# A change to a kernel

A Trainium2 kernel in raw Bass. Each change is traced through the code before it is run; then its result is given, and at the end why.

## The inputs

From the reference program:

~~~python
D_MODEL = 1024
BATCH = 1
SEQ = 512
DEPTH = 1
HEAD_DIM = 64
A_HEADS = 8
DIL_PATTERNS = ((128, 1), (512, 4), (2048, 16))
DIL_BLOCK = 128
B_HEADS = 8
B_KV_HEADS = 2
B_GROUP = B_HEADS // B_KV_HEADS
CMP_LEN = 32
CMP_STRIDE = 16
CMP_HIDDEN = 128
SEL_BLOCK = 64
SEL_TOPN = 16
SEL_Q_CHUNK = 64
CMP_OVERLAP = (1.0, 2.0, 2.0, 2.0, 1.0)
WIN_LEN = 512
WIN_BLOCK = 128
N_BRANCH = 3
REL_BUCKETS = 32
REL_MAX_DIST = 2048
N_HEADS_TOTAL = A_HEADS + B_HEADS
FFN_HIDDEN = ((-(-8 * D_MODEL // 3)) + 255) // 256 * 256
RMS_EPS = 1e-6
A_WIDTH = A_HEADS * HEAD_DIM
B_WIDTH = B_HEADS * HEAD_DIM
KV_WIDTH = B_KV_HEADS * HEAD_DIM
GATE_WIDTH = B_HEADS * N_BRANCH
IN_SPLITS = (A_WIDTH, A_WIDTH, A_WIDTH, B_WIDTH, KV_WIDTH, KV_WIDTH, KV_WIDTH, KV_WIDTH, KV_WIDTH, KV_WIDTH, GATE_WIDTH)
IN_WIDTH = sum(IN_SPLITS)
SCALE = HEAD_DIM ** -0.5
DEPTH_2 = 2
GRID_W = 64
CTX_LEN = 256
AXIS_DIM = HEAD_DIM // 2
ROPE_THETA = 10000.0
EPS = 1e-6
Q_BLOCK = 128
N_MOD = 6
GLA_HEADS = 4
def setup_inputs(seed=0):
    out = dict(first_inputs(seed))
    for name, value in second_inputs(seed + 1).items():
        if name != "x":
            out[name + "_2"] = value
    return out
def setup_inputs(seed=0):
    import zlib
    import numpy as np
    out = dict(_drawn_inputs(seed))
    spreads = {}
    factors = {'norm1_g': 4.904,
     'rel_bias': 3.523,
     'cmp_k_b1': 8.0,
     'cmp_v_b1': 5.941,
     'norm2_g': 3.127,
     'norm_mix_2': 5.705,
     'norm_ffn_2': 3.452,
     'gla_gate_b_2': 4.685,
     'gla_out_norm_2': 8.0,
     'att_q_norm_2': 8.0,
     'att_k_norm_2': 8.0,
     'swa_sink_2': 8.0,
     'swa_q_norm_2': 8.0,
     'swa_k_norm_2': 8.0,
     'router_group_b_2': 7.654,
     'router_expert_b_2': 7.583}
    for name, (base, spread) in spreads.items():
        noise = np.random.default_rng([zlib.crc32(name.encode()), seed]).standard_normal(out[name].shape)
        drawn = base * np.exp(spread * noise) if base else spread * noise
        out[name] = jnp.asarray(drawn.astype(out[name].dtype))
    for name, factor in factors.items():
        out[name] = (out[name] * factor).astype(out[name].dtype)
    return out
~~~

## The kernel

This version passes the check below. Parts that the changes do not touch are left out, as marked.

~~~python
from contextlib import ExitStack
import itertools
import numpy as np
import concourse.bass as bass
from concourse import mybir
F32 = mybir.dt.float32
U8, U32, I32 = mybir.dt.uint8, mybir.dt.uint32, mybir.dt.int32
ALU = mybir.AluOpType
ACT = mybir.ActivationFunctionType
AXX = mybir.AxisListType.X
P = 128
D = 1024
DK = D // P
SEQ, CTX = 512, 256
ST, CT = SEQ // P, CTX // P
# ... lines 16 to 89 left out
        self.sem, self.total = sem, 0
    def reserve(self, n):
        base = self.total
        self.total += n
        return base
class Chain:
    def __init__(self, eng, sem):
        self.eng, self.sem, self.n = eng, sem, 0
    def step(self, ins):
        ins.then_inc(self.sem, 1)
        self.n += 1
# ... lines 101 to 212 left out
        self.norm = norm(done) if callable(norm) else norm and TileNorm(k, norm, done, 0 if n == 8 else 4, inside=True)
        self.stores = callable(norm)
        self.begun, self.between, self.after = 0, None, None
# ... lines 216 to 293 left out
class DownBySeven(Stage):
# ... lines 295 to 297 left out
    ADDS = *((p, i, row) for p, rows in (("P1", "hl"), ("P5", "hl"), ("P6", "hl"), ("P4", "l"), ("P7", "l"), ("P2", "h")) for i in range(2)
             for row in rows), ("P3", 0, "h"), ("P3", 1, "h")
# ... lines 300 to 317 left out
        self.norm = norm(self.tile_done)
# ... lines 319 to 387 left out
    def vector(self, dve, ch):
# ... lines 389 to 392 left out
        def add(p, i, row):
            at, (n0, n1) = self.ADDS.index((p, i, row)), self.COLUMNS[p, row]
            if at:
                dve.wait_ge(k.partials_added.sem, self.added + at)
            x = k.X[:, i + (2 if row == "h" else 0), 512 * n0:512 * n1].rearrange("p (a n) -> p a n", n=512)
# ... lines 398 to 457 left out
class OutBySeven(Stage):
    SUMS = "S1", "S2", "S4", "T1", "T2", "S3", "T3", "T4"
    ADDS = *(("P1", i, row) for i in range(2) for row in "lh"), *(("P2", i, "l") for i in range(2)), *(("P3", i, "l") for i in range(2)), \
        *((p, i, row) for p in ("P6", "P5") for i in range(2) for row in "lh"), *((p, i, "h") for p in ("P7", "P4") for i in range(2))
# ... lines 462 to 476 left out
        self.norm = TileNorm(k, norm, self.tile_done, 0, inside=True)
        self.between, self.after = None, None
# ... lines 479 to 531 left out
    def vector(self, dve, ch):
# ... lines 533 to 537 left out
        def add(p, i, row):
            at, (n0, n1) = self.ADDS.index((p, i, row)), self.COLUMNS[p, row]
# ... lines 540 to 542 left out
            x = k.X[:, i + (2 if row == "h" else 0), 512 * n0:512 * n1].rearrange("p (a n) -> p a n", n=512)
# ... lines 544 to 582 left out
def copy(eng, name, out, src, scale=None):
    if name == "act":
        return eng.activation(out, src, ACT.Copy, scale=1.0 if scale is None else scale)
# ... lines 586 to 588 left out
class Norm(Stage):
    def __init__(self, k, sets, banks=8):
# ... lines 591 to 597 left out
        self.hn = k.norm_rows.reserve(len(self.tiles))
    def scalar(self, act, ch):
        k = self.k
        for i, t in enumerate(self.tiles):
            act.activation(k.HN[:, t, :], k.X[:, t, :], ACT.Square,
# ... lines 603 to 607 left out
    def vector(self, dve, ch):
# ... lines 609 to 611 left out
        dve.tensor_scalar(k.ss2[:, t0:t1], k.ss[:, t0:t1], 1.0 / D, EPS, ALU.mult, ALU.add).then_inc(k.norm_mean.sem, 1)
# ... lines 613 to 615 left out
        for i, t in enumerate(self.tiles):
            dve.tensor_scalar(k.HN[:, t, :], k.X[:, t, :], k.rstd[:, t:t + 1], None, ALU.mult).then_inc(k.norm_rows.sem, 1)
        self._take(dve, "dve")
    def tensor(self, pe):
        k = self.k
        for u, (i, c) in enumerate(self.units):
            ts = self.sets[i][0]
            if c == 0:
                pe.wait_ge(k.norm_rows.sem, self.hn + self.tiles.index(ts[-1]) + 1)
# ... lines 625 to 628 left out
    def _take(self, eng, name):
        k = self.k
        for u, (i, c) in enumerate(self.units):
            if self.banks.owners[u] != name:
                continue
            ts, gain, shift = self.sets[i]
# ... lines 635 to 637 left out
            if name == "act":
                ins = eng.activation(out, src, ACT.Identity, scale=gain(c), bias=shift(c) if shift else 0.0)
            elif shift:
                ins = eng.tensor_scalar(out, src, gain(c), shift(c), ALU.mult, ALU.add)
            else:
                ins = eng.tensor_scalar(out, src, gain(c), None, ALU.mult)
# ... lines 644 to 648 left out
class TileNorm(Stage):
    def __init__(self, k, sets, ready, first, hn=None, inside=False):
# ... lines 651 to 653 left out
        self.hn = k.HN if hn is None else hn
# ... lines 655 to 668 left out
    def square(self, act, i):
        k, t = self.k, self.tiles[i]
        self.ready(act, i)
        act.activation(self.hn[:, t, :], k.X[:, t, :], ACT.Square, accum_out=k.ss[:, t:t + 1]).then_inc(k.norm_squares.sem, 1)
        act.wait_ge(k.norm_squares.sem, self.squares + i + 1)
        act.activation(k.ss2[:, t:t + 1], k.ss[:, t:t + 1], ACT.Sqrt, scale=1.0 / D, bias=k.eps).then_inc(k.norm_roots.sem, 1)
    def tile(self, dve, ch, i):
# ... lines 676 to 679 left out
        dve.tensor_scalar(self.hn[:, t, :], k.X[:, t, :], k.rstd[:, t:t + 1], None, ALU.mult).then_inc(k.norm_rows.sem, 1)
# ... lines 681 to 689 left out
    def turn(self, pe, p):
        k = self.k
        pe.wait_ge(k.norm_rows.sem, self.rows + 2 * p + 2)
        for u in range(4 * p, 4 * p + 4):
            i, t, c = self.units[u]
            self.banks.may_fill(pe, u)
            for j in range(4):
                at = (c + j // 2) * P
                last = pe.transpose(self.banks.bank(u)[:, j * P:(j + 1) * P], self.hn[:, t + j % 2, at:at + P], k.ident[:, :])
            self.banks.filled(last)
    def take(self, eng, name, p):
        k = self.k
        for u in range(4 * p, 4 * p + 4):
            i, t, c = self.units[u]
            if self.banks.owners[u] != name:
                continue
            _, gain, shift = self.sets[i]
            self.banks.await_full(eng, u)
            for j in range(2):
                out, src = k.HT[:, c + j, t * P:(t + 2) * P], self.banks.bank(u)[:, 2 * P * j:2 * P * (j + 1)]
                if name == "act":
                    ins = eng.activation(out, src, ACT.Identity, scale=gain(c + j), bias=shift(c + j) if shift else 0.0)
                elif shift:
                    ins = eng.tensor_scalar(out, src, gain(c + j), shift(c + j), ALU.mult, ALU.add)
                else:
                    ins = eng.tensor_scalar(out, src, gain(c + j), None, ALU.mult)
                if j:
                    self.banks.take(u, ins)
class SoloNorm(TileNorm):
    def __init__(self, k, sets, ready, first):
        Stage.__init__(self, k)
        self.ready, self.hn = ready, k.HN
        self.tiles = [t for ts, _, _ in sets for t in ts]
        self.scales = [(gain, shift) for ts, gain, shift in sets for _ in ts]
        n = len(self.tiles)
        self.banks = Banks(k, alternate(2 * n), first, 4, lane=2)
        self.squares, self.roots, self.rows = k.norm_squares.reserve(n), k.norm_roots.reserve(n), k.norm_rows.reserve(n)
    def turn(self, pe, i):
        k, t = self.k, self.tiles[i]
        pe.wait_ge(k.norm_rows.sem, self.rows + i + 1)
        for u in (2 * i, 2 * i + 1):
            self.banks.may_fill(pe, u)
            for j in range(4):
                at = (u % 2 * 4 + j) * P
                last = pe.transpose(self.banks.bank(u)[:, j * P:(j + 1) * P], self.hn[:, t, at:at + P], k.ident[:, :])
            self.banks.filled(last)
    def take(self, eng, name, i):
        k, t = self.k, self.tiles[i]
        gain, shift = self.scales[i]
        for u in (2 * i, 2 * i + 1):
            if self.banks.owners[u] != name:
                continue
            self.banks.await_full(eng, u)
            for j in range(4):
                c = u % 2 * 4 + j
                out, src = k.HT[:, c, t * P:(t + 1) * P], self.banks.bank(u)[:, j * P:(j + 1) * P]
                if name == "act":
                    ins = eng.activation(out, src, ACT.Identity, scale=gain(c), bias=shift(c))
                else:
                    ins = eng.tensor_scalar(out, src, gain(c), shift(c), ALU.mult, ALU.add)
            self.banks.take(u, ins)
    def taken(self, pe, i):
        self.banks.taken(pe, 2 * i)
        self.banks.taken(pe, 2 * i + 1)
class RowAndTileNorm:
# ... lines 755 to 761 stand in the diff
            else:
                eng.wait_ge(k.row_normed.sem, self.rows + i - 1)
        self.norm = TileNorm(k, sets, ready, 0, hn, inside=True)
        self.behind, self.pairs = {1: [0], 2: [1]}, self.norm.pairs
        self.ctx_landed = ctx_landed
    def scalar(self, act, ch):
        k = self.k
        for i in range(2):
            self.norm.square(act, i)
        for i in range(ST):
            self.done(act, i)
            act.activation(self.hn[:, i, :], k.X[:, i, :], ACT.Square, accum_out=k.ss[:, i:i + 1]).then_inc(k.row_squares.sem, 1)
# ... lines 774 to 779 stand in the diff
            self.norm.take(act, "act", p)
    def tile(self, dve, ch, i):
        k = self.k
        if i == 0:
            self.norm.tile(dve, ch, 0)
            self.norm.tile(dve, ch, 1)
        dve.wait_ge(k.row_roots.sem, self.roots + i + 1)
        ch.step(dve.reciprocal(k.rstd[:, i:i + 1], k.ss2[:, i:i + 1]))
        ch.wait()
        dve.scalar_tensor_tensor(k.X[:, i, :], k.X[:, i, :], k.rstd[:, i:i + 1], self.gain, ALU.mult,
                                 ALU.mult).then_inc(k.row_normed.sem, 1)
        dve.wait_ge(k.row_normed.sem, self.rows + i + 1)
        self.norm.tile(dve, ch, i + 2)
    def take(self, eng, name, p):
        self.norm.take(eng, name, p)
    def vector(self, dve, ch):
        self.norm.vector(dve, ch)
    def turn(self, pe, p):
        self.norm.turn(pe, p)
    def tensor(self, pe):
        self.norm.tensor(pe)
    def gpsimd(self, pool):
        k = self.k
        pool.dma_start(self.away[:, ST:NT, :], k.X[:, ST:NT, :]).then_inc(k.small_landed.sem, 16)
        for i in range(ST):
            pool.wait_ge(k.row_normed.sem, self.rows + i + 1)
# ... lines 806 to 814 stand in the diff
        self.units = units
        self.banks = Banks(k, alternate(len(units)))
    def tensor(self, pe):
        for u, (src, rows, tiles, dst, scale) in enumerate(self.units):
            self.banks.may_fill(pe, u)
            for j, t in enumerate(tiles):
                last = pe.transpose(self.banks.bank(u)[0:rows, j * P:(j + 1) * P], src(t), self.k.ident[:, :])
            self.banks.filled(last)
    def _take(self, eng, name):
        for u, (src, rows, tiles, dst, scale) in enumerate(self.units):
            if self.banks.owners[u] == name:
                self.banks.await_full(eng, u)
                self.banks.take(u, copy(eng, name, dst, self.banks.bank(u)[0:rows, 0:len(tiles) * P], scale))
    def vector(self, dve, ch):
        self._take(dve, "dve")
    def scalar(self, act, ch):
        preload(act, self.k, ACT.Exp)
        self._take(act, "act")
class PairAttention(Stage):
    def __init__(self, k, packs, width, probs, off_t, sbufs, tbanks, recips, loads=None, side=None, before=0):
        super().__init__(k)
        self.before, self.then = before, None
        self.packs, self.loads, self.sbufs, self.side, self.recips = packs, loads or [], sbufs, side, recips
        self.Pb = probs
        self.PT = k.T[:, off_t:off_t + 4 * width].rearrange("p (b h n) -> p b h n", b=2, h=2)
        self.units = [(pi, ui, u) for pi, pk in enumerate(packs) for ui, u in enumerate(pk["units"])]
        self.ends = {}
        for n, (pi, ui, u) in enumerate(self.units):
            self.ends[pi] = n
        owners, self.chunks, self.rb = [], [[] for _ in self.units], {}
        turn = 0
        for i in range(len(self.units) + 3):
            j = i - 1
            if 0 <= j < len(self.units):
                u = self.units[j][2]
                nb = len(u["values"])
                if nb > 4 and u["n"] == width:
                    pieces = [(g // nb, g % nb, min(4, 2 * nb - g)) for g in range(0, 2 * nb, 4)]
                else:
                    pieces = [(h, b0, bn) for h in range(2) for b0, bn in self.pieces(u)]
                for h, b0, bn in pieces:
                    self.chunks[j].append((len(owners), h, b0, bn))
                    owners.append("act" if turn % 2 else "dve")
                    turn += 1
            j = i - 2
            if 0 <= j < len(self.units) and self.ends[self.units[j][0]] == j:
                self.rb[self.units[j][0]] = len(owners)
                owners.append("dve")
        self.wide, self.width = width > 512, width
        self.t = Banks(k, owners, 3 if self.wide else 2, tbanks)
        n, m = len(self.units), len(packs)
        self.s_full = k.scores_full.reserve(2 * n)
        spills = [self.wide and u["n"] > 512 for _, _, u in self.units]
        self.spills = [sum(spills[:i + 1]) for i in range(n)]
        self.spill = k.scores_spilled.reserve(sum(spills))
        self.s_top = k.scores_topped.reserve(2 * n)
        self.p_done = k.probs_done.reserve(2 * n)
        self.av = k.out_full.reserve(n)
        self.o_out = k.out_taken.reserve(m)
        self.rd = k.recips_done.reserve(m)
        self.es = k.sinks_done.reserve(2 * m if packs[0]["sink"] is not None else 0)
        self.mul = k.packs_scaled.reserve(m)
        self.add = k.packs_added.reserve(sum(not pk["first"] for pk in packs))
# ... lines 878 to 1161 left out
class Load(Stage):
    def __init__(self, k, pairs):
        super().__init__(k)
        self.pairs = pairs
        self.base = k.small_landed.reserve(16 * len(pairs))
    def gpsimd(self, pool, ch):
        for dst, src in self.pairs:
            pool.dma_start(dst, src).then_inc(self.k.small_landed.sem, 16)
        pool.wait_ge(self.k.small_landed.sem, self.base + 16 * len(self.pairs))
# ... lines 1171 to 1187 left out
class ModSums:
    ROUNDS = [(l, r) for l in range(2) for r in range(3)]
    HOOKS = 20
    def __init__(self, k, A, dram, bank, slots, acc, biases):
# ... lines 1192 to 1198 left out
        self.stored = k.mods_stored.reserve(16 * 16)
# ... lines 1200 to 1206 left out
    def gpsimd(self, pool):
        k, A = self.k, self.A
        for n in range(DK * len(self.ROUNDS)):
# ... lines 1210 to 1215 left out
            if c == DK - 1:
                if i >= 2:
                    pool.wait_ge(k.mods_added.sem, self.added + i - 1)
                for j in range(4):
                    at = 6144 * l + 2048 * r + 512 * j
                    row = bass.AP(tensor=A["mod_b_2"].tensor, offset=A["mod_b_2"].offset + at, ap=[[0, 2], [256, 2], [1, 256]])
                    pool.dma_start(self.biases[i % 2][32 * j:32 * j + 2], row).then_inc(k.mod_bias_landed.sem, 16)
# ... lines 1223 to 1241 left out
    def vector(self, dve, ch, h):
# ... lines 1243 to 1260 left out
        for i, last in enumerate(self.last):
            l, r = self.ROUNDS[i]
            if h == last + 1:
                dve.wait_ge(k.mods_full.sem, self.full + i + 1)
                dve.wait_ge(k.mod_bias_landed.sem, self.bias + 64 * (i + 1))
                if self.stores_before(i):
                    dve.wait_ge(k.mods_stored.sem, self.stored + self.stores_before(i))
# ... lines 1268 to 1290 left out
    def scalar_end(self, act):
        act.wait_ge(self.k.mods_stored.sem, self.stored + 16 * 16)
class Start(Stage):
    def __init__(self, k, x, sets, pairs):
        super().__init__(k)
        self.x, self.pairs = x, pairs
        self.small = k.small_landed.reserve(16 * len(pairs))
# ... lines 1298 to 1302 left out
        self.norm = TileNorm(k, sets, ready, 0)
    def small_landed(self, eng):
        eng.wait_ge(self.k.small_landed.sem, self.small + 16 * len(self.pairs))
    def gpsimd(self, pool, ch):
        for dst, src in self.pairs:
            pool.dma_start(dst, src).then_inc(self.k.small_landed.sem, 16)
    def scalar(self, act, ch):
        k = self.k
        for t in range(ST):
            act.dma_start(k.X[:, t, :], self.x[t * P:(t + 1) * P, :]).then_inc(k.x_landed_in[t], 16)
# ... lines 1313 to 1316 left out
        self.small_landed(act)
        for p in range(2):
            self.norm.take(act, "act", p)
    def vector(self, dve, ch):
# ... lines 1321 to 1323 left out
        self.small_landed(dve)
        for p in range(2):
            self.norm.take(dve, "dve", p)
    def tensor(self, pe):
        self.small_landed(pe)
# ... lines 1329 to 1347 left out
class BiasSpread(Stage):
    def __init__(self, k, buf, dram, spread, rows):
        super().__init__(k)
        self.buf, self.dram, self.spread, self.rows = buf, dram, spread, rows
        self.stored = k.small_landed.reserve(16)
    def gpsimd(self, pool, ch):
        self.rows.banks.taken(pool, 3)
        pool.dma_start(self.dram.rearrange("(a h) n -> h a n", a=2), self.buf).then_inc(self.k.small_landed.sem, 16)
        pool.wait_ge(self.k.small_landed.sem, self.stored + 16)
# ... lines 1357 to 1419 left out
class InProjection(Stage):
# ... lines 1421 to 1487 left out
    def vector(self, dve, ch):
        k = self.k
        for u, x in enumerate(self.units):
# ... lines 1491 to 1493 left out
            if u == self.last_of(self.READY):
                dve.wait_ge(k.small_landed.sem, self.load.base + 16 * len(self.load.pairs))
# ... lines 1496 to 1506 left out
class HeadNorm(Stage):
# ... lines 1508 to 1525 left out
    def vector_part(self, dve, ch, i, squares=None, table=None):
        k, rope = self.k, self.rope if table is None else table
        z = k.Zb(self.zw)
        for tiles, c0, heads, groups in self.parts[i:i + 1]:
# ... lines 1530 to 1545 left out
            for a, t in enumerate(tiles):
# ... lines 1547 to 1551 left out
                for hn, gain in groups if table is None else ():
                    xs = x[:, h0:h0 + hn, :]
                    ch.step(dve.tensor_tensor(xs, xs, gain.unsqueeze(1).to_broadcast((P, hn, HD)), ALU.mult))
                    h0 += hn
# ... lines 1556 to 1749 left out
        before = [self.ORDER[d].index(t) for d in range(2)]
# ... lines 1751 to 1794 left out
        ch.step(act.activation(k.gE, k.gE, ACT.Exp, scale=-1.0))
# ... lines 1796 to 1969 left out
        st = k.hstat[:, 0:NT * GH]
        ch.wait()
        dve.tensor_scalar(st, st, 1.0 / GDV, EPS, ALU.mult, ALU.add).then_inc(k.norm_mean.sem, 1)
        dve.wait_ge(k.norm_roots.sem, self.root + 1)
        ch.step(dve.reciprocal(st, st))
        for t in range(NT):
            self.lin.taken(dve, self.columns_of(3, t))
            g = z[:, t, GR:GR + 512].rearrange("p (h d) -> p h d", d=GDV)
            ch.step(dve.tensor_tensor(g, g, k.ggain[:, :].unsqueeze(1).to_broadcast((P, GH, GDV)), ALU.mult))
            ch.wait()
            for h in range(GH):
                c = slice(h * GDV, (h + 1) * GDV)
                dve.scalar_tensor_tensor(z[:, t, c], k.gO[:, t, c], k.hstat[:, t * GH + h:t * GH + h + 1], g[:, h, :],
                                         ALU.mult, ALU.mult)
    def gpsimd(self, pool, ch):
        k = self.k
        self.lin.taken(pool, 9)
        for lv in range(7):
            pool.wait_ge(k.gla_exp.sem, self.exp + lv + 1)
            L = k.gLR[lv % 2][:, 0]
            pool.tensor_tensor(L, L, k.gkT, ALU.mult).then_inc(k.gla_k.sem, 1)
        pool.wait_ge(k.gla_exp.sem, self.exp + 8)
        pool.tensor_tensor(k.gKD, k.gKD, k.gkT.unsqueeze(1).to_broadcast((P, 2, 2, NT * P)), ALU.mult).then_inc(k.gla_k.sem, 1)
class Loading(Stage):
    def __init__(self, k, pairs):
        super().__init__(k)
        self.pairs = pairs
        self.base = k.gate_rows.reserve(16 * len(pairs))
    def gpsimd(self, pool, ch):
        for dst, src in self.pairs:
            pool.dma_start(dst, src).then_inc(self.k.gate_rows.sem, 16)
    def vector(self, dve, ch):
        dve.wait_ge(self.k.gate_rows.sem, self.base + 16 * len(self.pairs))
class RowStores(Stage):
    def __init__(self, k, l, norm, gain, mods, rows_out, away):
        super().__init__(k)
        n = len(norm.tiles)
        self.norm, self.rows_out, self.away, self.l = norm, rows_out, away, l
        spare = k.Z[:, 4096:4096 + D]
        both = [(k.Z[:, 11264:11264 + D], k.Z[:, 12288:12288 + D]), (k.T[:, 6144:6144 + D], k.T[:, 7168:7168 + D])]
        self.sets = both[:len(mods)]
        self.gain, self.loads = spare, [(spare, gain)]
        for (g, shift), (shift_row, scale_row) in zip(self.sets, mods):
            self.loads += [(shift, shift_row), (g, scale_row)]
        self.landed = k.row_mods_landed.reserve(16 * len(self.loads))
        self.ready = k.row_gains_ready.reserve(len(self.sets))
        self.consts = k.small_landed.reserve(64)
        self.stored, self.spilled = k.rows_stored.reserve(16 * n), k.spilled.reserve(16 * n)
        self.n = n
    def place(self, i):
        return self.k.Z[:, 5120 + D * i:5120 + D * (i + 1)]
    def gpsimd(self, pool, ch):
        k, mo = self.k, self.k.mo
        for dst, src in self.loads:
            pool.dma_start(dst, src).then_inc(k.row_mods_landed.sem, 16)
        for dst, src in ((mo.iota, k.C["iota"]), (mo.token, k.C["token"]), (mo.before, k.C["before"]), (mo.pace, k.C["pace"][:, self.l, :])):
            pool.dma_start(dst, src).then_inc(k.small_landed.sem, 16)
        pool.wait_ge(k.row_gains_ready.sem, self.ready + len(self.sets))
        for i, t in enumerate(self.norm.tiles):
            gain, shift = self.sets[0 if t < ST else 1]
# ... lines 2030 to 2038 stand in the diff
        k = self.k
        dve.wait_ge(k.row_mods_landed.sem, self.landed + 16 * len(self.loads))
        for gain, _ in self.sets:
            dve.scalar_tensor_tensor(gain, gain, 1.0, self.gain, ALU.add, ALU.mult).then_inc(k.row_gains_ready.sem, 1)
    def await_consts(self, eng):
        eng.wait_ge(self.k.small_landed.sem, self.consts + 64)
    def await_rows(self, eng):
        eng.wait_ge(self.k.rows_stored.sem, self.stored + 16 * self.n)
    def await_spilled(self, eng):
        eng.wait_ge(self.k.spilled.sem, self.spilled + 16 * self.n)
class Router(Stage):
    def __init__(self, k, l, tiles, stores, rows_gate):
        super().__init__(k)
        self.l, self.tiles, self.stores, self.rows_gate = l, tiles, stores, rows_gate
        self.lots = [(0, len(tiles) - 2), (len(tiles) - 2, len(tiles))]
        self.banks = Banks(k, ["act", "dve", "dve"], 0 if len(tiles) == NT else 4, 4)
        self.e = k.step_done.reserve(4)
        self.gate = k.small_landed.reserve(16 * len(rows_gate))
        self.freed = k.places_free.reserve(1)
    def gpsimd(self, pool, ch):
        k = self.k
        self.stores.await_consts(pool)
        self.stores.await_spilled(pool)
        for dst, src in self.rows_gate:
            pool.dma_start(dst, src).then_inc(k.small_landed.sem, 16)
        self.stores.await_rows(pool)
    def await_gate(self, eng):
        eng.wait_ge(self.k.small_landed.sem, self.gate + 16 * len(self.rows_gate))
    def first_logits(self, pe, norm):
        for p in range(len(self.tiles) // 2 - 1):
            norm.pair_taken(pe, p)
        self.logits(pe, 0)
        keep_awake(pe, k=self.k, bank=norm.banks.first + 3, n=9)
    def logits(self, pe, u):
        k, (a, b) = self.k, self.lots[u]
        for x in range(2):
            for j in range(4):
                c = 2 * j + x
                at = (self.l * DK + c) * 20
                last = pe.matmul(self.banks.bank(u)[32 * j:32 * j + 32, 0:(b - a) * P], k.rwflat[:, at:at + 32],
                                 k.HT[:, c, a * P:b * P], start=(x == 0), stop=(x == 1))
        self.banks.filled(last)
    def tensor(self, pe):
        k = self.k
        self.stores.norm.pair_taken(pe, len(self.tiles) // 2 - 1)
        self.logits(pe, 1)
        for u, (a, b) in enumerate(self.lots):
            self.banks.taken(pe, u)
            for i in range(a, b):
                last = pe.transpose(k.ps[:, 2 + i // 4, i % 4 * P:i % 4 * P + P], k.rT[:, i * P:(i + 1) * P], k.ident[:, :])
        self.banks.filled(last)
        pe.drain().then_inc(k.places_free.sem, 1)
        keep_awake(pe, k, 7, 16)
    def scalar(self, act, ch):
        k, n = self.k, len(self.tiles)
        preload(act, k, ACT.Exp)
        self.banks.await_full(act, 0)
        self.banks.take(0, act.activation(k.rT[:, 0:self.lots[0][1] * P],
                                                 self.banks.bank(0)[:, 0:self.lots[0][1] * P], ACT.Copy))
        for i, (to, x) in enumerate(((k.rB, k.rG), (k.rG, k.rE))):
# ... lines 2099 to 2130 left out
        ordered = order.unsqueeze(1).to_broadcast((P, n, 4))
# ... lines 2132 to 2171 left out
class Dispatch(Stage):
# ... lines 2173 to 2201 left out
    def vector(self, dve, ch):
# ... lines 2203 to 2220 left out
        do(dve.tensor_tensor(mo.late, mo.pace, mo.end, ALU.subtract))
        do(dve.tensor_scalar(mo.late, mo.late, mo.spare, None, ALU.min))
        do(dve.tensor_tensor_scan(mo.first, mo.ones[:, 0:NEXP], mo.late, 0.0, ALU.mult, ALU.max))
# ... lines 2224 to 2415 left out
        e, before = w.expert_of(pe, 0), None
# ... lines 2417 to 2579 left out
        pool.indirect_dma_start(to, None, self.rows, bass.IndirectOffsetOnAxis(ap=self.k.row_token[:, t:t + 1], axis=0)
                                ).then_inc(landed[0], 16)
# ... lines 2582 to 2589 left out
class Combine(Stage):
    def __init__(self, k, tiles, y, out, back):
# ... lines 2592 to 2595 left out
        self.stored = k.out_stored.reserve(16 * n)
# ... lines 2597 to 2608 left out
    def scalar(self, act, ch):
        k = self.k
        for i, t in enumerate(self.tiles):
            act.wait_ge(k.both_done.sem, self.done + i + 1)
            act.dma_start(self.out[t * P:(t + 1) * P, :], k.X[:, t, :]).then_inc(k.out_stored.sem, 16)
        act.wait_ge(k.out_stored.sem, self.stored + 16 * len(self.tiles))
    def vector(self, dve, ch):
        k, mo = self.k, self.k.mo
        for i, t in enumerate(self.tiles):
# ... lines 2618 to 2625 left out
            dve.tensor_tensor(k.X[:, t, :], k.X[:, t, :], acc, ALU.add).then_inc(k.both_done.sem, 1)
class CombineProject(Stage):
    BUFFERS = 4
    def __init__(self, k, y, w, gains, norm, first_load, late_loads, rope, qT, kT, scale, early, back):
# ... lines 2630 to 2633 left out
        self.norm = SoloNorm(k, norm, lambda eng, i: eng.wait_ge(k.both_done.sem, self.done + i + 1), 0)
        self.small = k.small_landed.reserve(16 * (1 + len(late_loads)))
# ... lines 2636 to 2655 left out
    def rows(self, i):
        at = 14016 - 2 * D * (self.BUFFERS - i % self.BUFFERS)
        return self.k.Z[:, at:at + 2 * D].rearrange("p (s n) -> p s n", s=2)
# ... lines 2659 to 2663 left out
    def gpsimd(self, pool, ch):
        k = self.k
        self.back.await_stored(pool)
        for i in range(NT):
            if i == self.BUFFERS:
                pool.dma_start(*self.first_load).then_inc(k.small_landed.sem, 16)
# ... lines 2670 to 2676 left out
        for dst, src in self.late_loads:
            pool.dma_start(dst, src).then_inc(k.small_landed.sem, 16)
        pool.wait_ge(k.small_landed.sem, self.small + 16 * (1 + len(self.late_loads)))
# ... lines 2680 to 2733 left out
        norm = self.norm
# ... lines 2735 to 2791 left out
        k, norm = self.k, self.norm
# ... lines 2793 to 2824 left out
    def add_rows(self, dve, ch, i):
# ... lines 2826 to 2838 left out
        dve.tensor_tensor(k.X[:, i, :], k.X[:, i, :], acc, ALU.add).then_inc(k.both_done.sem, 1)
    def make_tables(self, dve, ch):
        k, rope = self.k, self.rope
        dve.wait_ge(k.small_landed.sem, self.small + 16 * (1 + len(self.late_loads)))
        for table, gain in zip(self.tables, self.gains):
            ch.step(dve.tensor_tensor(table[:, :, 0, :], rope[:, :, 0, :], gain.unsqueeze(1).to_broadcast((P, ST, HD)), ALU.mult))
            for o in range(0, HD, 16):
                s = o ^ 16
                ch.step(dve.tensor_tensor(table[:, :, 1, o:o + 16], rope[:, :, 1, o:o + 16],
                                          gain[:, s:s + 16].unsqueeze(1).to_broadcast((P, ST, 16)), ALU.mult))
# ... lines 2849 to 2889 left out
        k, s, half, which = self.k, self.slots[u // 4], u // 2 % 2, u % 2
# ... lines 2891 to 2894 left out
    def begin(self, pe, u, norm=None):
# ... lines 2896 to 2933 left out
def two_blocks(nc, A, C, out, scratch):
    ctx = ExitStack()
    with ctx:
# ... lines 2937 to 2941 left out
        def tally(name):
            return Tally(sem(name))
# ... lines 2944 to 2947 left out
        k.X = sb("X", [P, NT, D])
# ... lines 2949 to 2992 left out
        k.HN = T[:, 0:NT * D].rearrange("p (t n) -> p t n", n=D)
# ... lines 2994 to 3005 left out
        xflat = k.X[:, :, :].rearrange("p t n -> p (t n)")
# ... lines 3007 to 3023 left out
        rowgain = k.Z[:, 0:D]
# ... lines 3025 to 3032 left out
            x = k.Z[:, at[0]:at[0] + size]
            at[0] += size
            return x.rearrange(pattern, **dims) if pattern else x
        mo.chosen = zb(2 * NT * NEXP, "p (a n e) -> p a n e", a=2, n=NT)
        mo.either, mo.rank = zb(NT * NEXP), zb(NT * NEXP, "p (n e) -> p n e", n=NT)
        mo.tmp = zb(2 * NT * NEXP, "p (a n e) -> p a n e", a=2, n=NT)
        mo.joined, mo.sums = zb(NT * NEXP), zb(NT * NEXP + 1)
        mo.iota_quad, mo.listed = zb(NEXP), zb(P)
        mo.count, mo.quarters, mo.end, mo.first, mo.last, mo.pace, mo.late = (zb(NEXP) for _ in range(7))
        mo.spare = zb(1)
        mo.at, mo.at_quad, mo.at_row = (zb(2 * NT) for _ in range(3))
        mo.weight = sb("weight", [P, 2, NT])
        mo.iota, mo.before, mo.ones, mo.token = zb(P), zb(P), zb(P), zb(NT)
        bound = quads_bound(NT * P)
        mo.both = [k.Z[:, at[0] + 2 * D * i:at[0] + 2 * D * (i + 1)].rearrange("p (s n) -> p s n", s=2) for i in range(ST)]
        mo.ended, mo.expert = zb(NEXP), zb(1)
        mo.row_hot = zb(2 * NT * P, "p (u n) -> p u n", u=2 * NT)
        mo.quad_hot = zb(4 * NT * bound, "p (u n) -> p u n", u=2 * NT)
        k.down_places = T[:, 0:DOWNS * SLOT].rearrange("p (a n) -> p a n", a=DOWNS)
        mo.wgu = k.Z[:, 0:6 * SLOT].rearrange("p (q j n) -> p q j n", q=3, j=2)
        wd1, wd3 = wide[:, 2 * PLACES * SLOT:(2 * PLACES + 1) * SLOT], xflat[:, 0:SLOT]
        mo.wd = [[wd1[:, 0:1024], wd1[:, 1024:SLOT]], [T[:, 10240:11264], k.Z[:, 12288:13312]], [wd3[:, 0:1024], wd3[:, 1024:SLOT]]]
        mo.wd_first, mo.wd_last = wd1, wd3
        mo.rowgate, mo.ysb, mo.xT, mo.xg = k.X[:, 2, :], k.X[:, 3, :], k.X[:, 4, :].rearrange("p (c n) -> p c n", c=DK), k.X[:, 5, :]
        mo.tail = [k.Z[:, SLOT * q:SLOT * q + SLOT] for q in range(3)]
        mo.silu, mo.hid = k.Z[:, 13312:13568], k.Z[:, 13568:13824]
        mo.hidT = k.gw[:, 0, :].rearrange("p (c n) -> p c n", c=2)
        k.landed = [sem(f"weights_landed_{i}") for i in range(SLOTS)]
        k.weights_used = sem("weights_used")
        k.stage_done = sem("stage_done")
        k.bias_spread = sem("bias_spread")
        k.step_done, k.small_landed = tally("step_done"), tally("small_landed")
        k.x_landed_in = [sem(f"x_tile_landed_{t}") for t in range(ST)]
        k.norm_squares, k.norm_mean = tally("norm_squares"), tally("norm_mean")
        k.row_squares, k.row_roots, k.row_normed = tally("row_squares"), tally("row_roots"), tally("row_normed")
        k.norm_roots, k.norm_rows = tally("norm_roots"), tally("norm_rows")
        k.scores_full, k.scores_topped, k.probs_done = tally("scores_full"), tally("scores_topped"), tally("probs_done")
        k.recips_done, k.sinks_done = tally("reciprocals_done"), tally("sinks_done")
        k.packs_scaled, k.packs_added = tally("packs_scaled"), tally("packs_added")
        k.out_full, k.out_taken = tally("out_full"), tally("out_taken")
        k.bias_landed = [tally(f"bias_landed_{q}") for q in range(2)]
        k.bias_used, k.gates_done = tally("bias_used"), tally("gates_done")
        k.gla_gates, k.gla_logs, k.gate_rows = tally("gla_gates"), tally("gla_logs"), tally("gate_rows_landed")
        k.gla_heads = tally("gla_heads")
        k.gla_diff, k.gla_exp, k.gla_k, k.gla_qk = tally("gla_diff"), tally("gla_exp"), tally("gla_k"), tally("gla_qk")
        k.rows_stored, k.lists_ready = tally("rows_stored"), tally("lists_ready")
        k.gu_landed = [tally(f"gate_up_landed_{i}") for i in range(PLACES)]
        k.down_landed = [tally(f"down_landed_{i}") for i in range(DOWNS)]
        k.gate_copied, k.up_copied, k.down_copied = ({n: tally(f"{w}_copied_by_{n}") for n in ("scalar", "vector")}
                                                     for w in ("first_rows", "last_rows", "down"))
        k.places_free = tally("places_free")
        k.tiles_back, k.late_tiles_back, k.gates_landed = tally("tiles_back"), tally("late_tiles_back"), tally("gates_landed")
        k.spilled = tally("tiles_spilled")
        k.row_mods_landed, k.row_gains_ready, k.tokens_ready = tally("row_mods_landed"), tally("row_gains_ready"), tally("row_tokens_ready")
        k.moe_sems = {n: tally("moe_" + n) for n in ("x_transposed", "x_out_act", "x_out_dve", "gu_half", "gu_full", "silu_ready", "hid_ready",
                                                     "hid_transposed", "hid_out", "y_full", "y_out_act", "y_out_dve")}
        k.x_landed, k.second_landed = tally("rows_landed"), tally("second_rows_landed")
        k.token_landed = [tally(f"token_rows_landed_{i}") for i in range(NT)]
        k.y_stored = tally("y_stored")
        k.out_stored = tally("out_stored")
# ... lines 3093 to 3098 stand in the diff
        k.mod_bias_landed, k.mods_used = tally("mod_bias_landed"), tally("mods_used")
        k.mods_full, k.mods_added, k.mods_turned, k.mods_taken, k.mods_stored = (
            tally("mods_" + n) for n in ("full", "added", "turned", "taken", "stored"))
        k.lanes = [(tally(f"psum_full_{i}"), {"act": tally(f"psum_taken_by_scalar_{i}"), "dve": tally(f"psum_taken_by_vector_{i}")})
                   for i in range(3)]
        k.psum_full = k.lanes[0][0]
        dve_order, act_order, pool_order = sem("vector_order"), sem("scalar_order"), sem("gpsimd_order")
        k.rg = Ring(k)
        stages = []
        add = stages.append
        def bc(ap, n, off=0, parts=P):
            return bass.AP(tensor=ap.tensor, offset=ap.offset + off, ap=[[0, parts], [1, n]])
        table = T[0:33, 10752:10768]
        hot = T[0:33, 9472:9472 + 2 * ROW].rearrange("p (a n) -> p a n", a=2)
        first = [(k.ident[:, :], C["ident"]), (k.gains[:, :, :], A["gains"]), (table, A["table"]), (hot, C["hot"]), (k.cc[:, :, :], A["cc"])]
        pairs = [(k.cmpmask[:, :, :], C["cmpmask"]), (k.cmpvalid[:, :], C["cmpvalid"]),
                 (k.maskf, C["glamask"]),
                 (k.gateb[:, :], A["gateb"]), (k.b1[:, :], A["b1"]), (k.posT[:, :], A["posT"]),
                 (k.ggain[:, :], bc(A["gla_out_norm_2"], GDV)), (k.sink[:, :], bc(A["swa_sink_2"], SWA_HEADS)),
                 (k.w2[:, 0, :], A["cmp_k_w2"][0]), (k.w2[:, 1, :], A["cmp_v_w2"][0]), *[(k.gw[32 * j:32 * j + 32, :, :], A["gw"]) for j in range(4)]]
        for i, n in enumerate(("att_q_norm_2", "att_k_norm_2", "swa_q_norm_2", "swa_k_norm_2")):
            pairs.append((k.hgain[:, i, :], bc(A[n], HD)))
        for l in range(2):
            pairs += [(k.rw[:, l, :, 0:4], A["router_group_w_2"][l].rearrange("(c p) n -> p c n", p=P)),
                      (k.rw[:, l, :, 4:20], A["router_expert_w_2"][l].rearrange("(c p) n -> p c n", p=P)),
                      (k.rb[:, l, 0:4], bc(A["router_group_b_2"], 4, 4 * l)),
                      (k.rb[:, l, 4:20], bc(A["router_expert_b_2"], 16, 16 * l))]
        bias_rows = T[0:8, 8192:8192 + 2 * ROW].rearrange("p (a n) -> p a n", a=2)
        seq, allt, ctxt = list(range(ST)), list(range(NT)), list(range(ST, NT))
        def cols_of(ts):
            return slice(ts[0] * P, (ts[-1] + 1) * P)
        def gain(i):
            return lambda c: k.gains[:, i, c:c + 1]
        def hT(c, t):
            return k.HT[:, c, t * P:(t + 1) * P]
        def to_z(w, off=0):
            z = k.Zb(w)
            return lambda eng, name, ch, t, c0, cn, ps: copy(eng, name, z[:, t, off + c0:off + c0 + cn], ps)
        def cols(z, c, n=P):
            return lambda t: z[:, t, c:c + n]
        def head_pair(z, c0, r):
            return cols(z, c0 + r * P)
        scale = HD ** -0.5
        begin, rows_of_bias = Start(k, A["x"][0], [(seq, gain(0), None)], first), BiasRows(k, table, hot, bias_rows)
        z = k.Zb(IN_W)
        def turned(at, dst, scale=None):
            return ("turned", at, P, dst, scale)
        def rows(at, n, mine=False):
            return ("rows", at, n, None if mine else z, at)
        blocks = [[turned(KC, rawT[:, 0, :]), turned(VC, rawT[:, 1, :]), turned(KSL, qkT[:, 12, :]), rows(VSL, P)],
                  [turned(KW, qkT[:, 13, :]), rows(VW, P + 24, True)],
                  [turned(AQ + b * P, qkT[:, b, :], scale) for b in range(4)],
                  [turned(AK + b * P, qkT[:, 4 + b, :]) for b in range(4)],
                  [rows(AV, 512)],
                  [turned(BQ + b * P, qkT[:, 8 + b, :], scale) for b in range(4)]]
        start, spread, small = ModStart(k), BiasSpread(k, bias_rows, scratch["bias"], scratch["spread"], rows_of_bias), Load(k, pairs)
        projection = InProjection(k, A["w_in"][0], blocks, small, Compress(k, A, rawT[:, 0, :], rawT[:, 1, :]),
                                  begin, rows_of_bias)
        add(Together(k, begin, start, spread, small, projection))
        def bias_of(h):
# ... lines 3159 to 3195 left out
        def residual(eng, name, ch, t, c0, cn, ps):
            x = k.X[:, t, c0:c0 + cn]
            return eng.tensor_tensor(x, ps, x, ALU.add)
        projection.early.then = OutBySeven(k, A["w_out"][0], [(seq, gain(1), None)])
        add(projection.early.then)
        wg, wu = A["w_gate"][0], A["w_up"][0]
        xctx = k.X[:, ST:NT, :].rearrange("p t n -> p (t n)")
# ... lines 3203 to 3208 left out
        projection.early.then.after = lambda pe: feed.begin(pe, 1)
# ... lines 3210 to 3218 left out
        away = scratch["away"].rearrange("(t p) n -> p t n", p=P)
        start = Load(k, [(rowgain, bc(A["norm_f_g"], D)), (k.X[:, ST:NT, :], A["ctx_2"][0].rearrange("(t p) n -> p t n", p=P))])
        rows = k.Z[:, D:7 * D].rearrange("p (t n) -> p t n", n=D)
        shrink = DownBySeven(k, hidT, A["w_down"][0], wide[:, SLOTS * SLOT:SLOTS * SLOT + 5632],
                             k.Z[:, 7 * D:7 * D + 2816].rearrange("p (c n) -> p c n", n=256),
                             lambda done: RowAndTileNorm(
                                 k, mod_sets(0, 0, True)[::-1], rowgain, rows, done, (k.small_landed, start.base + 32),
                                 away, [(evenrope, C["rope"])]))
        add(Together(k, start, shrink))
        def gated_take(gates):
            def fn(eng, name, ch, t, c0, cn, ps):
                g = gates[:, 0 if t < ST else 1, c0:c0 + cn]
                x = k.X[:, t, c0:c0 + cn]
# ... lines 3232 to 3237 left out
        def gate_loads(l, m, n, to=None):
            return [((k.gatebc if to is None else to)[:, r, :], bc(scratch["mods"], D, (l * 2 + r) * 6144 + m * D)) for r in range(n)]
        k.gate_loads, k.C = gate_loads, C
        k.expertgate = k.ring[:, 1:3, 1024:SLOT]
        def row_stores(l, projection, sets):
            mods = [[bc(scratch["mods"], D, (l * 2 + r) * 6144 + m * D) for m in (3, 4)] for r in range(sets)]
            projection.row_stores = RowStores(k, l, projection.norm, bc(A["norm_ffn_2"], D, D * l), mods, scratch["h"][l], away)
            return projection.row_stores
        def moe(l, tiles, head, combine):
            h, y = scratch["h"][l], scratch["y"][l]
            projection = head[-1]
            first, late = ([(0, 3), (4, 6)], [(3, 4)]) if l == 0 else ([(0, 2)], [(2, 4)])
# ... lines 3250 to 3252 left out
            experts = Experts(k, l, A, router, dispatch, h, y, *([(k.X[:, a:b, :], away[:, a:b, :]) for a, b in x] for x in (first, late)),
# ... lines 3254 to 3284 left out
        add(Together(k, Load(k, [(k.X[:, :, :], away)]), even))
        even.then = Linear(k, hT, DK, A["ev_w_out_2"][0], D, allt, gated_take(k.gatebc), ["dve"] * 12,
                           norm=mod_sets(0, 1, True))
        head = [Loading(k, gate_loads(0, 2, 2)), row_stores(0, even.then, 2), even.then]
        oddgate = k.Z[:, 9920:9920 + D].unsqueeze(1)
# ... lines 3290 to 3313 left out
        odd.then = Linear(k, hT, DK, A["od_w_out_2"][0], D, seq, gated_take(oddgate), ["dve"] * 8, norm=mod_sets(1, 1, False))
# ... lines 3315 to 3350 left out
def lay_out(inputs):
# ... lines 3352 to 3364 left out
    down = np.asarray(inputs["exp_w_down_2"]).reshape(2, NEXP, 1, 2, P, D)
# ... lines 3366 to 3383 left out
def build(nc, inputs):
# ... lines 3385 to 3389 left out
    out = nc.dram_tensor("out_x", (1, SEQ, D), F32, kind="ExternalOutput").ap()
    scratch = {"bias": nc.dram_tensor("bias_rows", (16, ROW), F32, kind="Internal").ap(),
               "spread": nc.dram_tensor("bias_spread", (16, P, ROW), F32, kind="Internal").ap(),
               "h": [nc.dram_tensor(f"moe_rows_{l}", (n * P, D), F32, kind="Internal").ap() for l, n in enumerate((NT, ST))],
               "y": [nc.dram_tensor(f"moe_out_{l}", (quads_bound(n * P), P, D), F32, kind="Internal").ap()
                     for l, n in enumerate((NT, ST))],
               "away": nc.dram_tensor("rows_away", (NT * P, D), F32, kind="Internal").ap(),
               "mods": nc.dram_tensor("mod_rows", (2, 2, 6144), F32, kind="Internal").ap()}
# ... lines 3398 to 3406 left out
~~~

## The check

Each version is built for the chip and then run in the instruction-level simulator with its race detector on. The run must end, and the outputs must be finite and agree with the reference within bounds. A version can fail by a data race, a semaphore race, a deadlock, NaN or inf, wrong values, a read of memory that it has not written, or a refusal by the build. The simulator fills memory that was never written with NaN and refuses most reads of bytes that still belong to an earlier tile.

## Change 1, to the kernel above

~~~diff
--- before.py
+++ after.py
@@ -755,7 +755,7 @@
     def __init__(self, k, sets, gain, hn, done, ctx_landed, away, late):
         self.k, self.gain, self.hn, self.done, self.away, self.late = k, gain, hn, done, away, late
         self.squares, self.roots, self.rows = k.row_squares.reserve(ST), k.row_roots.reserve(ST), k.row_normed.reserve(ST)
-        self.stored = k.small_landed.reserve(16 * (ST + 1 + len(late)))
+        self.stored, self.stored_last = k.small_landed.reserve(16 * (ST + len(late))), k.last_row_stored.reserve(16)
         def ready(eng, i):
             if i < 2:
                 eng.wait_ge(ctx_landed[0].sem, ctx_landed[1])
@@ -774,6 +774,8 @@
             act.wait_ge(k.row_squares.sem, self.squares + i + 1)
             act.activation(k.ss2[:, i:i + 1], k.ss[:, i:i + 1], ACT.Sqrt, scale=1.0 / D, bias=k.eps).then_inc(k.row_roots.sem, 1)
             self.norm.square(act, i + 2)
+            if i == ST - 1:
+                act.dma_start(self.away[:, i, :], k.X[:, i, :]).then_inc(k.last_row_stored.sem, 16)
             for p in self.behind.get(i, ()):
                 self.norm.take(act, "act", p)
         for p in self.norm.rest:
@@ -806,9 +808,11 @@
             if i == ST - 1:
                 for dst, src in self.late:
                     pool.dma_start(dst, src).then_inc(k.small_landed.sem, 16)
-            pool.dma_start(self.away[:, i, :], k.X[:, i, :]).then_inc(k.small_landed.sem, 16)
+            if i < ST - 1:
+                pool.dma_start(self.away[:, i, :], k.X[:, i, :]).then_inc(k.small_landed.sem, 16)
     def rows_stored(self, eng):
-        eng.wait_ge(self.k.small_landed.sem, self.stored + 16 * (ST + 1 + len(self.late)))
+        eng.wait_ge(self.k.small_landed.sem, self.stored + 16 * (ST + len(self.late)))
+        eng.wait_ge(self.k.last_row_stored.sem, self.stored_last + 16)
 class Transposes(Stage):
     def __init__(self, k, units):
         super().__init__(k)
@@ -2030,9 +2034,11 @@
             row = self.place(i)
             pool.wait_ge(k.norm_rows.sem, self.norm.rows + i + 1)
             pool.dma_start(self.away[:, t, :], k.X[:, t, :]).then_inc(k.spilled.sem, 16)
-            ch.step(pool.tensor_tensor(row, self.norm.hn[:, t, :], gain, ALU.mult))
+            for c in range(0, D, 256):
+                ch.step(pool.tensor_tensor(row[:, c:c + 256], self.norm.hn[:, t, c:c + 256], gain[:, c:c + 256], ALU.mult))
             ch.wait()
-            ch.step(pool.tensor_tensor(row, row, shift, ALU.add))
+            for c in range(0, D, 256):
+                ch.step(pool.tensor_tensor(row[:, c:c + 256], row[:, c:c + 256], shift[:, c:c + 256], ALU.add))
             ch.wait()
             pool.dma_start(self.rows_out[t * P:(t + 1) * P, :], row).then_inc(k.rows_stored.sem, 16)
     def vector(self, dve, ch):
@@ -3093,6 +3099,7 @@
         k.scores_spilled = tally("scores_spilled")
         k.head_squares, k.head_roots, k.heads_normed = tally("head_squares"), tally("head_roots"), tally("heads_normed")
         k.both_done = tally("both_done")
+        k.last_row_stored = tally("last_row_stored")
         k.sums_made, k.partials_added, k.parts_full = tally("sums_made"), tally("partials_added"), tally("product_parts_full")
         k.mods_ready = sem("mods_ready")
         k.mod_landed = [tally(f"mod_weights_landed_{i}") for i in range(3)]
~~~

### Trace

1. The diff, in order.
   - `RowAndTileNorm.__init__`: the `small_landed` reservation drops from 16·(ST+1+len(late)) to 16·(ST+len(late)), and 16 are reserved on a new tally `last_row_stored`.
   - `scalar`: after `self.norm.square(act, i + 2)` at i = 3, ScalarE issues a DMA from `k.X[:, 3, :]` to `away[:, 3, :]`, +16 on `last_row_stored`.
   - `gpsimd`: the row store is skipped at i = 3.
   - `rows_stored`: waits for the smaller count, then for the new tally.
   - `RowStores.gpsimd`: the 1024-column multiply and add each become four 256-column pieces on Pool.
   - `two_blocks`: creates `k.last_row_stored`.

2. Counts on `small_landed`. ST = 512/128 = 4 and `late` is `[(evenrope, C["rope"])]`, length 1. The old reservation is 16·6 = 96: one ctx store, four rows, one late load. The new one is 16·5 = 80. Increments issued now are the ctx store (`self.away[:, ST:NT, :]`), rows 0, 1 and 2, and the rope load, which makes five DMAs and 80. `rows_stored` waits for `self.stored + 16 * (ST + len(self.late))` = stored + 80. Reservation, increments and wait agree, so later bases on the tally stay exact. An 80 cannot be met early by this range's own increments, because no sixth increment belongs to this range.

3. Counts on `last_row_stored`. One reservation of 16, one DMA with `then_inc(..., 16)`, and a wait for `stored_last + 16`. The base is 0, as the tally is new and has no other user in the diff. A whole multiple of 16 is awaited, which is what the Trainium skill (DMA: Bandwidth & Descriptors) requires for landed data. The DMA has its own semaphore, so another issuing engine's DMA cannot fill its count.

4. Is the tally there when the constructor reads it? `k.last_row_stored = tally("last_row_stored")` stands beside `both_done`, before `stages = []`. The lambda making `RowAndTileNorm` is passed to `DownBySeven` later. The name exists. One more semaphore is allocated; the full list depends on SLOTS, PLACES and DOWNS, which are left out, and the growth is one.

5. Does ScalarE's DMA read X tile 3 only after it is final? VectorE finishes tile i with `scalar_tensor_tensor(k.X[:, i, :], ...)` and increments `row_normed`; tile 3 brings it to rows + 4. ScalarE never waits on that value by name in the new line. It calls `self.norm.square(act, 5)` first, and `TileNorm.square` begins with `self.ready(act, i)`. In `ready`, i = 5 is not below 2, so it executes `eng.wait_ge(k.row_normed.sem, self.rows + i - 1)`, that is rows + 4.
   - i = 0: square(2) waits rows + 1, no DMA.
   - i = 2: square(4) waits rows + 3, no DMA.
   - i = 3: square(5) waits rows + 4, then the DMA.
   The wait precedes the DMA on the same sequencer and names the completion of the write. The read is ordered.

6. Neighbours on ScalarE. The Square in square(5) reads `k.X[:, t, :]` and writes `hn[:, t, :]`, a slice of Z (`rows = k.Z[:, D:7 * D]`), so two reads of X tile 3 overlap harmlessly. Earlier, `activation(self.hn[:, i, :], k.X[:, i, :], Square)` also only reads X. VectorE's `norm.tile(dve, ch, 5)` reads X and writes `hn`. Nothing printed in this norm writes X tile 3 after rows + 4.

7. Does ScalarE hold up Pool or deadlock? ScalarE waits for rows + 4, which VectorE reaches after `row_roots` for i = 3; ScalarE issues that Sqrt before square(5). VectorE then waits in `norm.tile` for a root that square(5) supplies. The added DMA issue waits on nothing of its own, so no cycle is added. The Pool loop still runs `wait_ge(k.row_normed.sem, self.rows + i + 1)` at i = 3 before the rope load, so the load's order against earlier work is unchanged.

8. Legality of the DMA. Source is a [128, 1024] F32 slice of SBUF, destination is `away[:, 3, :]` of the view `"(t p) n -> p t n"`, the same pair of APs as on Pool before. There is no cast, accumulate or PSUM; the Trainium skill puts plain copies on SP/ACT. Partition is dim 0, k = 16, and descriptors are far below the 65,535 limit.

9. Who reads `away` row 3 or overwrites X tile 3 next? `Load(k, [(k.X[:, :, :], away)])` reads all of `away`, and X may be reused in between. The guard is `rows_stored(eng)`, which now carries both waits, so every caller gets both. Its callers are in left-out lines. One question stays open: whether some engine relied on a later cumulative `small_landed` value instead of `rows_stored`, since such a value formerly implied this store too. No printed line does so; `Load` itself waits only for its own range after issuing, so a guard before it has to exist, and the purpose-made method is the visible one.

10. Waiters for the rope. The rope load is inside the 80 and inside the same method. A hidden waiter computing from `stored` by hand would see a changed layout, but no such line is printed.

11. `RowStores` pieces. `range(0, 1024, 256)` gives c = 0, 256, 512, 768. Multiply: output `row[:, c:c+256]`, inputs `hn[:, t, c:c+256]` and `gain[:, c:c+256]`, all [128, 256] F32 in SBUF. `gain` and `shift` are [P, D] APs from `both`, and `row` is `place(i)`; all slice cleanly. The last piece ends at 1024. Places run from Z 5120 to 5120 + 6·1024 = 11264, where the gain set begins, so there is no overlap. No variable named `c` is needed afterwards.

12. Does the wait cover all pieces? `step` does `then_inc(self.sem, 1)` and `n += 1`, so four steps raise n by 4. The body of `Chain.wait` is left out; its use elsewhere, with several steps before one wait in `make_tables` and `vector_part`, fits a wait for the full n. For i = 0 from base b: multiplies bring b + 4, the wait asks for it, adds bring b + 8, the wait asks again, then the DMA reads `row`. The Trainium skill (GPSIMD Engine Reference) says consecutive Pool instructions are no barrier between cores. Here the four pieces touch disjoint columns, and the dependent adds come behind the semaphore wait. Each in-place add reads only its own columns.

13. Row i+1 writes another place, so the outgoing DMA of row i is not disturbed. The input wait `norm_rows >= rows + i + 1` still stands ahead of the first piece. Element arithmetic is identical, so values do not change.

14. Weighing. No fault is established. The riskiest new access is the ScalarE DMA read of `k.X[:, 3, :]`, closed by `eng.wait_ge(k.row_normed.sem, self.rows + i - 1)` with i = 5. What remains is the unseen callers of `rows_stored`; were one to bypass it, the result would be a data race on X or `away`. The forecast is a pass.

Verdict before the run: it passes the check (chance of passing: 84 in 100).

### Result

The version passed the check. It also gave the right result on a Trainium2 chip.

## Why change 1 passed

A near version failed with a semaphore race:

~~~text
SemaphoreRace: Activation (I-19627) increments semaphore 110:small_landed from 624 to 640 and is not ordered after Pool (I-24223)'s wait for it >= 624, which can be met by Pool (I-24214) (incremented it to 560), Pool (I-24216) (incremented it to 576), Pool (I-24218) (incremented it to 592), Pool (I-24220) (incremented it to 608), Pool (I-24222) (incremented it to 624) and also by Pool (I-24216) (incremented it to 576), Pool (I-24218) (incremented it to 592), Pool (I-24220) (incremented it to 608), Pool (I-24222) (incremented it to 624) and this update: on hardware the wait may pass after either.
~~~

From that version to this one:

~~~diff
--- before.py
+++ after.py
@@ -756,5 +756,5 @@
         self.k, self.gain, self.hn, self.done, self.away, self.late = k, gain, hn, done, away, late
         self.squares, self.roots, self.rows = k.row_squares.reserve(ST), k.row_roots.reserve(ST), k.row_normed.reserve(ST)
-        self.stored = k.small_landed.reserve(16 * (ST + 1 + len(late)))
+        self.stored, self.stored_last = k.small_landed.reserve(16 * (ST + len(late))), k.last_row_stored.reserve(16)
         def ready(eng, i):
             if i < 2:
@@ -776,5 +776,5 @@
             self.norm.square(act, i + 2)
             if i == ST - 1:
-                act.dma_start(self.away[:, i, :], k.X[:, i, :]).then_inc(k.small_landed.sem, 16)
+                act.dma_start(self.away[:, i, :], k.X[:, i, :]).then_inc(k.last_row_stored.sem, 16)
             for p in self.behind.get(i, ()):
                 self.norm.take(act, "act", p)
@@ -812,5 +812,6 @@
                 pool.dma_start(self.away[:, i, :], k.X[:, i, :]).then_inc(k.small_landed.sem, 16)
     def rows_stored(self, eng):
-        eng.wait_ge(self.k.small_landed.sem, self.stored + 16 * (ST + 1 + len(self.late)))
+        eng.wait_ge(self.k.small_landed.sem, self.stored + 16 * (ST + len(self.late)))
+        eng.wait_ge(self.k.last_row_stored.sem, self.stored_last + 16)
 class Transposes(Stage):
     def __init__(self, k, units):
@@ -3099,4 +3100,5 @@
         k.head_squares, k.head_roots, k.heads_normed = tally("head_squares"), tally("head_roots"), tally("heads_normed")
         k.both_done = tally("both_done")
+        k.last_row_stored = tally("last_row_stored")
         k.sums_made, k.partials_added, k.parts_full = tally("sums_made"), tally("partials_added"), tally("product_parts_full")
         k.mods_ready = sem("mods_ready")
~~~

The change moves the store of X row 3 from Pool's queue to ScalarE's. It could most easily have broken in the count on `small_landed`, where Pool's DMAs in this range also increment. The line that keeps it right is `.then_inc(k.last_row_stored.sem, 16)`, with its own wait in `rows_stored`.

In the near version the ScalarE store incremented `small_landed`. The message shows Pool waiting for 624. Pool's own increments reach 624, but four of them (576 to 624) plus the Activation increment can meet that wait as well. The wait therefore did not say which DMAs had landed. Nothing ordered the Activation increment after it or after the increments that it counted. Which stage issues that Pool wait is not printed.

Now the five remaining DMAs in the range (ctx rows, rows 0 to 2, rope) are all Pool's and give 80, the number awaited, and the ScalarE store is counted alone. The rule comes from the message; the DMA skill page says the same of two DMAs in flight sharing one semaphore. In the kernel before the change every store of this range was on Pool's queue.

The data side holds by `eng.wait_ge(k.row_normed.sem, self.rows + i - 1)` inside `square(act, 5)`, which is rows + 4 before the DMA is issued.

The trace in hindsight. The forecast was right. Steps 2 and 3 decided the semaphores: five DMAs give 80 against a wait for stored + 80, and the new tally gives 16 against 16. Step 5 decided the data: i = 5 waits for rows + 4. Recounted, the places in step 11 end at 5120 + 6·1024 = 11264, as said.

Steps 9 and 10 rested on left-out callers of `rows_stored`; the pass shows that none of them was broken in the simulator. Step 12 took the body of `Chain.wait` from its use elsewhere, and the clean run agrees. Step 3 named the separate semaphore as the protection but did not spell out the race that a shared one gives.

To carry over. When one DMA of a counted group moves to another engine's queue, check whether waits on the shared semaphore could be met by its increment in place of another's, and recount reservation, increments and wait if it gets its own semaphore.
